# Two-layer transformer with neighbourhood attention, windowed attention and Fourier mixing branches

A Trainium2 kernel in Tile, and a series of changes to it. Each change is traced through the code, then its result is given.

The kernel streams 424 packed weight tiles: `load_to` brings each into a `raw` slot by DMA, `hi_to` makes a rounded F32R copy on ScalarE, and `lo_to` subtracts that copy from the raw tile on Vector or GpSimd. `mm3` then forms most products from three matmuls over the high and low parts, accumulating in one of 8 PSUM slots. Activations and temporaries share the 60 slots of the tag `act`, the high and low weights share the 8 slots of the tag `w`, and raw weights have 5. In `mix`, generators for projections and their evacuations are advanced by `fill` and `pieces` between steps of the attention blocks, and `ready` forces a result that a block needs. Semaphores and slot releases follow from the recorded reads and writes of each tile, and a slot is reused only after the readers of its earlier tile.

## The inputs

The reference program's inputs, by name, type and shape:

~~~text
x: float32 [1, 256, 1024]
c: float32 [1, 1024]
ctx: float32 [1, 256, 1024]
c_ctx: float32 [1024]
w_ada: float32 [2, 1024, 9216]
b_ada: float32 [2, 9216]
g_ffn1: float32 [2, 1024]
ffn1_w13: float32 [2, 1024, 5632]
ffn1_w2: float32 [2, 2816, 1024]
g_mix: float32 [2, 1024]
w_in: float32 [2, 1024, 5888]
na_bias: float32 [2, 8, 15, 31]
wa_sink: float32 [2, 8]
w_br: float32 [2, 3, 512, 1024]
w_out: float32 [2, 1024, 1024]
g_ffn2: float32 [2, 1024]
ffn2_w13: float32 [2, 1024, 5632]
ffn2_w2: float32 [2, 2816, 1024]
g_final: float32 [1024]
~~~

## The kernel

This version passes the check below. Parts that the changes do not touch are left out, as marked.

~~~python
from contextlib import ExitStack
import numpy as np
import concourse.bass as bass
from concourse import mybir
F32 = mybir.dt.float32
F32R = mybir.dt.float32r
AF = mybir.ActivationFunctionType
ALU = mybir.AluOpType
PSUM = bass.MemoryType.PSUM
D = 1024
KD = D // 128
DEPTH = 2
NLAT = 256
NCTX = 256
NT = NLAT + NCTX
DFF = 2816
KH = DFF // 2 // 128
HD = 64
GRID_W = 64
ROWS = NLAT // GRID_W
WIN_R = 8
WIN_C = 16
WINDOW = 128
O_NA_Q, O_NA_K, O_NA_V, O_FN, O_WA_Q, O_WA_K, O_WA_V, O_GATE = (
    0, 512, 1024, 1536, 2048, 2560, 2688, 2816)
EPS = 1e-6
NEG = -1e30
SUB = 8
N_SUB = 424
N_ACT = 60
TAIL = 3
FOLD = (1, 2, 3)
EARLY_GATES = 6, 12
DUES = [[0.76, 0.237, 2.231, 2.747, 2.824, 1.036, 0.573, 0.572, 1, 7.458],
        [0.8, 0.9, 1.044, 1.349, 1.9, 0.994, 0.21, 0.494, 2, 5.963]]
class Weights:
    def __init__(self, nc, src, raw_p, w_p):
        self.nc, self.src, self.raw_p, self.w_p = nc, src, raw_p, w_p
        self.order, self.pos = [], 0
        self.loaded = self.n_hi = self.n_lo = 0
        self.raw, self.hi, self.lo = {}, {}, {}
        self.on_tile = None
        self.lo_engine = nc.vector
        self.ahead = 1
    def load_to(self, n):
        while self.loaded < min(n, N_SUB):
            t = self.raw_p.tile([128, SUB * 128], F32, tag="raw", name="raw")
            self.nc.sync.dma_start(out=t, in_=self.src[self.loaded])
            self.raw[self.loaded] = t
            self.loaded += 1
    def hi_to(self, n):
        while self.n_hi < min(n, N_SUB):
            i = self.n_hi
            self.load_to(i + 1)
            wh = self.w_p.tile([128, SUB * 128], F32R, tag="w", name="wh")
            self.nc.scalar.activation(out=wh, in_=self.raw[i], func=AF.Copy)
            self.hi[i] = wh
            self.n_hi += 1
    def lo_to(self, n):
        while self.n_lo < min(n, N_SUB):
            i = self.n_lo
            self.hi_to(i + 1)
            wl = self.w_p.tile([128, SUB * 128], F32R, tag="w", name="wl")
            raw, size = self.raw.pop(i), SUB * 128
            step = size if self.lo_engine is self.nc.vector else size // 4
            for o in range(0, size, step):
                s = slice(o, o + step)
                self.lo_engine.tensor_tensor(out=wl[:, s], in0=raw[:, s], in1=self.hi[i][:, s].bitcast(F32), op=ALU.subtract)
            del raw
            self.lo[i] = wl
            self.n_lo += 1
    def align(self, n):
        while self.pos % n:
            self.next(None)
    def next(self, key, width=1):
        n, o = divmod(self.pos, SUB)
        assert o + width <= SUB
        if o == 0:
            self.hi.pop(n - 1, None)
            self.lo.pop(n - 1, None)
            self.lo_to(n + 1)
            self.hi_to(n + 1 + self.ahead)
            self.load_to(self.n_lo + 5)
        elif o == SUB // 2:
            self.lo_to(n + 1 + self.ahead)
        if self.on_tile and o % self.tile_step == 2:
            self.on_tile()
        self.order.append((key, width))
        self.pos += width
        s = slice(o * 128, (o + width) * 128)
        return self.hi[n][:, s], self.lo[n][:, s]
class Background:
    def __init__(self, em):
# ... lines 94 to 107 left out
    def load_to(self, n):
        em = self.em
        while self.n_loaded < min(n, len(self.loads)):
            t = em.raw_p.tile([128, D], F32, tag="ada", name="ada", bufs=2)
            em.nc.sync.dma_start(out=t, in_=em.d["w_ada"][self.loads[self.n_loaded]])
            self.tiles[self.n_loaded] = t
            self.n_loaded += 1
    def _sum(self, l, g, j, v, i):
        self.load_to(i + 1)
        self.em.ada_sum(self.tiles[i], l, g, j, v)
        if self.steps[self.at][0] != self._sum or self.steps[self.at][1][4] != i:
            self.tiles.pop(i)
            self.load_to(i + 3)
        return True
    def _fin(self, l, g, nv):
        self.em.ada_finish(l, g, slice(0, nv), slice(0, KD))
        self.done.add((l, g))
    def step(self, n):
        while n > 0 and self.at < len(self.steps):
            f, a = self.steps[self.at]
            self.at += 1
            if f(*a):
                n -= 1
    def need(self, l, g):
        while (l, g) not in self.done:
            self.step(1)
class Norm:
    def __init__(self, em, l, g, n, ready=None):
        self.em, self.l, self.g, self.n, self.ready = em, l, g, n, ready
        self.r, self.sums, self.u, self.hn = {}, {}, {}, {}
        self.work, self.at, self.late = {}, 0, lambda: None
        vs = range(n // 256)
        self.order = [(v, k) for v in vs for k in range(KD)]
    def stage1(self, *vs):
        em, nc = self.em, self.em.nc
        ps = em.ps()
        n = 2 * len(vs)
        for i in range(n):
            s = slice(vs[0] * 256 + i * 128, vs[0] * 256 + (i + 1) * 128)
            nc.tensor.matmul(ps[:, i:i + 1], lhsT=em.ssq[:, s], rhs=em.mean, start=True, stop=em.sq7 is None)
            if em.sq7 is not None:
                nc.tensor.matmul(ps[:, i:i + 1], lhsT=em.sq7[:, s], rhs=em.mean, start=False, stop=True)
        t, r = em.small(), em.small()
# ... lines 151 to 153 left out
        nc.scalar.activation(out=s[:, :n], in_=r[:, :n], func=AF.Sqrt)
        for i, v in enumerate(vs):
            self.sums[v] = s[:, 2 * i:2 * i + 2]
    def stage2(self, *vs):
        em = self.em
        ps = em.ps()
        for i, v in enumerate(vs):
            for j in range(2):
                c = slice(i * 256 + j * 128, i * 256 + (j + 1) * 128)
                em.nc.tensor.matmul(ps[:, c], lhsT=self.sums[v][:, j:j + 1].to_broadcast([128, 128]),
                                    rhs=em.ident, start=True, stop=True)
            self.r[v] = ps[:, i * 256:(i + 1) * 256]
    def _step(self, t):
        em, nc = self.em, self.em.nc
        sh, sc = em.mod[self.l, 3 * self.g], em.mod[self.l, 3 * self.g + 1]
        if t < len(self.order):
            v, k = self.order[t]
            s = slice(v * 256, (v + 1) * 256)
            if v == 0:
                self.u[k] = (em.act(), em.act())
            hs = em.tmp()[:, :256]
            nc.vector.scalar_tensor_tensor(out=hs, in0=self.r[v], scalar=sc[:, v, k:k + 1], in1=em.h[k][:, s],
                                           op0=ALU.mult, op1=ALU.mult)
            nc.scalar.activation(out=self.u[k][0][:, s], in_=hs, func=AF.Identity, bias=sh[:, v, k:k + 1])
            self.work[t] = hs
        if 0 <= t - 1 < len(self.order):
            v, k = self.order[t - 1]
            s = slice(v * 256, (v + 1) * 256)
            hi, lo = self.u[k]
            nc.vector.scalar_tensor_tensor(out=lo[:, s], in0=self.work.pop(t - 1), scalar=sh[:, v, k:k + 1],
                                           in1=hi[:, s].bitcast(F32), op0=ALU.add, op1=ALU.subtract)
    def _first(self, k):
        em, nc = self.em, self.em.nc
        hn, u32 = em.tmp(), em.tmp()
        nc.gpsimd.tensor_tensor(out=hn, in0=em.h[k], in1=self.first_r, op=ALU.mult)
        sh, sc = em.mod[self.l, 3 * self.g], em.mod[self.l, 3 * self.g + 1]
# ... lines 190 to 195 left out
        self.late = lambda: (nc.vector if k % 2 else nc.gpsimd).tensor_tensor(
            out=lo, in0=u32, in1=hi.bitcast(F32), op=ALU.subtract)
    def chunks(self, k):
        if self.ready:
            while self.at < min(k + 2, KD):
                late = self.late
                self._first(self.at)
                late()
                self.at += 1
                if self.at + 1 < KD:
                    self.ready(self.at + 1)
            if self.at == KD:
                self.late()
                self.late = lambda: None
            return
        while self.at < min(k + 2, len(self.order) + 1):
            if self.at < len(self.order):
                v, c = self.order[self.at]
                self.em.bg.need(self.l, 3 * self.g + 1)
                if v not in self.r:
                    self.stage1(v)
                    self.stage2(v)
            self._step(self.at)
            self.at += 1
    def all(self):
        return [self.u[k] for k in range(KD)]
class Emit:
    def __init__(self, ctx, tc, d):
        self.tc, self.nc, self.d = tc, tc.nc, d
        pool = lambda name, bufs, **k: ctx.enter_context(tc.tile_pool(name=name, bufs=bufs, **k))
        self.const = pool("const", 1)
        self.act_p = pool("act", N_ACT)
        self.raw_p = pool("raw", 5)
        self.w_p = pool("w", 8)
        self.mod_p = pool("mod", 2)
        self.sm_p = pool("sm", 4)
        self.ps_p = pool("ps", 8, space=PSUM)
        self.W = Weights(self.nc, d["ws"], self.raw_p, self.w_p)
        self.mod = {}
    def ps(self):
        return self.ps_p.tile([128, 512], F32, tag="ps", name="ps")
    def act(self):
        return self.act_p.tile([128, NT], F32R, tag="act", name="act")
    def tmp(self):
        return self.act_p.tile([128, NT], F32, tag="act", name="tmp")
    def small(self, n=4):
        return self.sm_p.tile([128, n], F32, tag="sm", name="sm", bufs=16)
    def mm3(self, ps, w, x, start, stop):
        mm = self.nc.tensor.matmul
        mm(ps, lhsT=w[0], rhs=x[0], start=start, stop=False)
        mm(ps, lhsT=w[0], rhs=x[1], start=False, stop=False)
        mm(ps, lhsT=w[1], rhs=x[0], start=False, stop=stop)
    def split(self, src, dst, scale=None):
        nc = self.nc
        hi, lo = dst
        if scale is None:
            nc.scalar.activation(out=hi, in_=src, func=AF.Copy)
            nc.vector.tensor_tensor(out=lo, in0=src, in1=hi.bitcast(F32), op=ALU.subtract)
        else:
            nc.scalar.activation(out=hi, in_=src, func=AF.Copy, scale=scale)
            nc.vector.scalar_tensor_tensor(out=lo, in0=src, scalar=scale, in1=hi.bitcast(F32),
                                           op0=ALU.mult, op1=ALU.subtract)
    def ada_sum(self, w, l, g, j, v, half=None):
        if (l, g) not in self.mod:
            self.mod[l, g] = self.mod_p.tile([128, 2, KD], F32, tag=f"mod{g}", name=f"mod{g}")
        m = self.mod[l, g][:, v, j:j + 1]
        ks = slice(0, D) if half is None else slice(half * 512, half * 512 + 512)
        self.nc.vector.tensor_tensor_reduce(out=self.dump[:, ks], in0=w, in1=self.silu_row[:, v, ks], scale=1.0,
                                            scalar=m if half else 0.0, op0=ALU.mult, op1=ALU.add, accum_out=m)
    def ada_finish(self, l, g, vs, js, src=None):
        nc = self.nc
        m = self.mod[l, g][:, vs, js]
        b = self.b_ada[:, l, g, js][:, None, :].to_broadcast(list(m.shape))
        nc.vector.tensor_tensor(out=m, in0=m if src is None else src, in1=b, op=ALU.add)
        if g in (1, 4, 7):
            gain = self.gains[:, l, g // 3, js][:, None, :].to_broadcast(list(m.shape))
            nc.vector.scalar_tensor_tensor(out=m, in0=m, scalar=1.0, in1=gain, op0=ALU.add, op1=ALU.mult)
        elif g in (2, 8):
            nc.vector.tensor_scalar(out=m, in0=m, scalar1=0.5, scalar2=None, op0=ALU.mult)
    def first_loads(self, half):
        self.first_w["scale", half] = [self.tmp() for _ in range(KD)]
        for i, t in enumerate(self.first_w["scale", half]):
            self.nc.sync.dma_start(out=t, in_=self.d["w_ada_sc"][half, i])
        yield
        for k in range(half * 4, half * 4 + 4):
            self.first_w[k] = [self.tmp() for _ in range(2)]
            for i, t in enumerate(self.first_w[k]):
                self.nc.sync.dma_start(out=t, in_=self.d["w_ada"][0, 0, k, :, i * 512:i * 512 + 512])
            if k % 2:
                self.W.load_to(min(3, k // 2 + 1))
    def first_scale(self, half):
        nc = self.nc
        ps, row, pt = self.ps(), self.tmp(), self.ps()
        for i, w in enumerate(self.first_w.pop(("scale", half))):
            nc.tensor.matmul(ps[:2, :], lhsT=self.silu_c[:, i, :], rhs=w, start=i == 0, stop=i == KD - 1)
            if i % 2:
                yield
        nc.scalar.activation(out=row[:2, :], in_=ps[:2, :], func=AF.Copy)
        for j in range(4):
            nc.tensor.matmul(pt[:, 2 * j:2 * j + 2], lhsT=row[:2, j * 128:j * 128 + 128], rhs=self.ident[:2, :2],
                             start=True, stop=True)
        if half == 0:
            self.mod[0, 1] = self.mod_p.tile([128, 2, KD], F32, tag="mod1", name="mod1")
        self.ada_finish(0, 1, slice(0, 2), slice(half * 4, half * 4 + 4),
                        pt[:, :8].rearrange("p (j v) -> p v j", v=2))
    def first_shift(self, k):
        for half, w in enumerate(self.first_w.pop(k)):
            for v in range(2):
                self.ada_sum(w, 0, 0, k, v, half)
        self.ada_finish(0, 0, slice(0, 2), slice(k, k + 1))
    def setup(self):
        nc, d = self.nc, self.d
        c = self.const
        cin = c.tile([128, KD, 2], F32, name="cin")
        nc.sync.dma_start(out=cin, in_=d["c"])
        self.silu_c = c.tile([128, KD, 2], F32, name="silu_c")
        nc.scalar.activation(out=self.silu_c, in_=cin, func=AF.Silu)
        self.ident = c.tile([128, 128], F32, name="ident")
        nc.sync.dma_start(out=self.ident, in_=d["ident"])
        rows = [self.tmp() for _ in range(4)]
        for i, t in enumerate(rows):
            nc.sync.dma_start(out=t[:1, :], in_=d["c_row"][i:i + 1])
        self.b_ada = c.tile([128, DEPTH, 9, KD], F32, name="b_ada")
        nc.sync.dma_start(out=self.b_ada, in_=d["b_ada"])
        self.gains = c.tile([128, DEPTH, 3, KD], F32, name="gains")
# ... lines 321 to 324 left out
        self.h = [c.tile([128, NT], F32, name=f"h{k}") for k in range(KD)]
# ... lines 326 to 331 left out
        self.silu_row = c.tile([128, 2, D], F32, name="silu_row")
        self.dump = c.tile([128, D], mybir.dt.bfloat16, name="dump")
        self.bg = Background(self)
        self.mean = c.tile([128, 1], F32, name="mean")
        nc.vector.memset(self.mean, 1.0 / D)
        ones = c.tile([1, 128], F32, name="ones")
        nc.vector.memset(ones, 1.0)
        self.W.lo_engine = nc.gpsimd
        for i, t in enumerate(rows):
            ps = self.ps()
# ... lines 342 to 354 left out
        norm.stage2(0, 1)
        norm.first_r = self.tmp()
        nc.scalar.activation(out=norm.first_r[:, :256], in_=norm.r[0], func=AF.Copy)
        nc.scalar.activation(out=norm.first_r[:, 256:], in_=norm.r[1], func=AF.Copy)
        self.first_shift(1)
        self.g_fin = c.tile([128, KD], F32, name="g_fin")
        self.cos = c.tile([128, NLAT], F32, name="cos")
        self.sin = c.tile([128, NLAT], F32, name="sin")
        self.masks = c.tile([128, 11, NLAT], F32, name="masks")
        nc.gpsimd.memset(self.masks[:, 10, :], 0.0)
        self.sink = c.tile([128, DEPTH, 4, 4], F32, name="sink")
        self.nsink = c.tile([128, DEPTH, 4, 4], F32, name="nsink")
        return norm
    def setup_mix(self):
        nc, d = self.nc, self.d
        nc.sync.dma_start(out=self.g_fin, in_=d["g_final"])
        nc.sync.dma_start(out=self.cos, in_=d["cos"])
        nc.sync.dma_start(out=self.sin, in_=d["sin"])
        nc.sync.dma_start(out=self.masks[:, 8:10, :], in_=d["wa_mask"])
        nc.sync.dma_start(out=self.sink, in_=d["sink"].partition_broadcast(128))
        yield
        nc.gpsimd.tensor_scalar(out=self.nsink, in0=self.sink, scalar1=-1.0, scalar2=None, op0=ALU.mult)
    def mix_loads(self, l):
        self.raw_dft = [self.tmp() for _ in range(2)]
        self.nc.sync.dma_start(out=self.raw_dft[0], in_=self.d["dft_n"])
        self.nc.sync.dma_start(out=self.raw_dft[1][:, :256], in_=self.d["dft_d"])
        self.na_bias_load(l, 0)
        self.na_bias_load(l, 1)
    def stat(self, j, lo, hi, first=False):
        nc = self.nc
        h = self.h[j][:, lo:hi]
        if j == 0:
            self.ssq, self.sq7 = self.tmp(), None
            nc.gpsimd.tensor_tensor(out=self.ssq[:, lo:hi], in0=h, in1=h, op=ALU.mult)
        elif j < KD - 1 or first:
            sq = self.tmp()[:, :hi - lo]
            if first:
                nc.scalar.activation(out=sq, in_=h, func=AF.Square)
            else:
                nc.gpsimd.tensor_tensor(out=sq, in0=h, in1=h, op=ALU.mult)
            add = nc.vector if first else nc.gpsimd
            add.tensor_tensor(out=self.ssq[:, lo:hi], in0=self.ssq[:, lo:hi], in1=sq, op=ALU.add)
        else:
            if self.sq7 is None:
                self.sq7 = self.tmp()
            nc.scalar.activation(out=self.sq7[:, lo:hi], in_=h, func=AF.Square)
    def add_to_h(self, ps, l, g, j, v):
        h = self.h[j][:, v * 256:(v + 1) * 256]
        self.nc.vector.scalar_tensor_tensor(out=h, in0=ps, scalar=self.mod[l, g][:, v, j:j + 1], in1=h,
                                            op0=ALU.mult, op1=ALU.add)
    def project_out(self, tiles, x, l, gate, n, nxt):
        kx = len(x)
        def group(j, lo, hi):
            ps = self.ps()
            for k in range(kx):
                w = self.W.next(tiles(j, k))
                self.mm3(ps[:, :hi - lo], w, (x[k][0][:, lo:hi], x[k][1][:, lo:hi]), k == 0, k == kx - 1)
            for v in range(lo // 256, hi // 256):
                self.add_to_h(ps[:, v * 256 - lo:(v + 1) * 256 - lo], l, gate, j, v)
            if nxt is not None:
                self.stat(j, lo, hi)
        tail = TAIL if nxt is not None and n == NT else 0
        for j in range(KD - tail):
            group(j, 0, n)
        for j in range(KD - tail, KD):
            group(j, 0, NLAT)
        if nxt is None:
            return
        if not tail:
            nxt.stage1(0)
            nxt.stage2(0)
        for i in range(tail):
            group(KD - tail + i, NLAT, NT)
            if i == 0:
                nxt.stage1(0)
            elif i == 1:
                nxt.stage2(0)
                nxt.chunks(3)
    def ffn(self, l, which, n, norm, nxt):
        nc, W = self.nc, self.W
        gate = 2 if which == 1 else 8
        w13, w2 = f"ffn{which}_w13", f"ffn{which}_w2"
        def swish(pa, pb):
            s = self.tmp()
            nc.scalar.activation(out=s[:, :n], in_=pa[:, :n], func=AF.Silu)
            nc.vector.tensor_tensor(out=s[:, :n], in0=s[:, :n], in1=pb[:, :n], op=ALU.mult)
            gh, gl = self.act(), self.act()
            self.split(s[:, :n], (gh[:, :n], gl[:, :n]))
            return gh, gl
        def first(passes):
            pss = [self.ps() for _ in range(4)]
            W.lo_engine = nc.gpsimd if norm.ready else nc.vector
            for vs in passes:
                lo, hi = 256 * vs[0], 256 * (vs[-1] + 1)
                for k in range(KD):
                    norm.chunks(vs[0] * KD + k + (not norm.ready))
                    if norm.ready:
                        if k == 0:
                            scale = self.first_scale(1)
                        for _ in range(2):
                            next(scale, None)
                    if vs == (0,) and n == NT:
                        if k == 2:
                            norm.stage1(1)
                        elif k == 4:
                            norm.stage2(1)
                    x = tuple(t[:, lo:hi] for t in norm.u[k])
                    for q in range(4):
                        w = W.next((w13, l, k * 128, (q % 2) * DFF + (q // 2) * 128))
                        self.mm3(pss[q][:, lo:hi], w, x, k == 0, k == KD - 1)
            W.lo_engine = nc.vector
            W.ahead = 2
            return [swish(pss[0], pss[1]), swish(pss[2], pss[3])]
        for half in range(2):
            g = []
            if half == 0:
                g = first([(0, 1)] if norm.ready else [(0,), (1,)] if n == NT else [(0,)])
                u = norm.all()
                ux = [(a[:, :n], b[:, :n]) for a, b in u]
            self.W.on_tile = lambda: self.bg.step(1)
            self.W.tile_step = 4 if l == 0 else 8
            for i in range(half * KH + len(g), (half + 1) * KH):
# ... lines 477 to 493 left out
    def project_rows(self, l, u, col, lo, hi, before=None):
# ... lines 495 to 497 left out
        for k in range(KD):
# ... lines 499 to 501 left out
            for t, ps in enumerate(pss):
                s = slice(lo + t * 128, lo + (t + 1) * 128)
                mm(ps, lhsT=u[k][0][:, s], rhs=w[0], start=k == 0, stop=False)
                mm(ps, lhsT=u[k][0][:, s], rhs=w[1], start=False, stop=False)
                mm(ps, lhsT=u[k][1][:, s], rhs=w[0], start=False, stop=k == KD - 1)
        return pss
    def split_heads(self, ps):
        out = []
        for a in range(2):
            t = self.act()
            t4 = t.rearrange("p (h s d) -> p h s d", s=2, d=HD)
            src = ps[:, a * 256:(a + 1) * 256].rearrange("p (h d) -> p h d", d=HD)
            self.split(src, (t4[:, :, 0, :], t4[:, :, 1, :]))
            out.append(t)
        return out
    def fourier(self, l, norm, n):
        nc, d = self.nc, self.d
        raw = self.raw_dft
        def lat(k):
            norm.chunks(k)
            if k == 2:
                norm.stage1(1)
            elif k == 4:
                norm.stage2(1)
        def pairs(pss):
            out = []
            for ps in pss:
                t = (self.act(), self.act())
                self.split(ps, t)
                out.append(t)
            return out
        def folded(pss):
            t, a, b = self.tmp(), self.tmp(), self.tmp()
            nc.scalar.activation(out=t, in_=pss[1], func=AF.Copy)
            nc.vector.tensor_tensor(out=a, in0=pss[0], in1=t, op=ALU.add)
            nc.vector.tensor_tensor(out=b, in0=pss[0], in1=t, op=ALU.subtract)
            return a, b
        x = self.project_rows(l, norm.u, O_FN, 0, NLAT, lat)
        norm.chunks(KD + 1)
        parts, x = x, []
        def ctx(k):
            norm.chunks(KD + k)
            if k == 5:
                x.append(folded(parts))
        if n > NLAT:
            parts = self.project_rows(l, norm.u, O_FN, NLAT, n, ctx)
        else:
            norm.chunks(2 * KD)
        yield
        x.append(folded(parts))
        self.W.lo_engine = nc.vector
        yield
        x = [pairs(t) for t in x]
        yield
        dft, = pairs(raw[:1])
        bd = (self.act(), self.act())
        self.split(raw[1][:, :256], (bd[0][:, :256], bd[1][:, :256]))
        yield
        ys, out = [], []
        def along_tokens(fc):
            fs = slice(fc * 128, (fc + 1) * 128)
            pss = []
            for s in range(n // 256):
                ps = self.ps()
                for i, t in enumerate(x[s]):
                    c = slice(i * 256, (i + 1) * 256)
                    self.mm3(ps[:, c], (t[0][:, fs], t[1][:, fs]), (dft[0][:, c], dft[1][:, c]), True, True)
                pss.append(ps)
# ... lines 570 to 576 left out
        def along_channels(fc):
            ps = self.ps()
            for s, y in enumerate(ys[fc]):
                for i in range(2):
                    b, c = slice(i * 128, (i + 1) * 128), slice(i * 256, (i + 1) * 256)
                    self.mm3(ps[:, s * 256:(s + 1) * 256], (bd[0][:, b], bd[1][:, b]),
                             (y[0][:, c], y[1][:, c]), i == 0, i == 1)
            ys[fc] = None
            f = self.act()[:, :n], self.act()[:, :n]
            self.split(ps[:, :n].rearrange("p (s e k) -> p s e k", e=2, k=128),
                       [a.rearrange("p (s k e) -> p s e k", e=2, k=128) for a in f])
            out.append(f)
# ... lines 589 to 594 left out
        yield out
    def na_bias_load(self, l, p):
        self.nc.sync.dma_start(out=self.masks[:, p % 2 * 4:p % 2 * 4 + 4, :], in_=self.d["na_bias"][l, p])
    def attention(self, makers, fill):
        nc = self.nc
        blocks = []
        def scores(b, i):
            nk, k0 = len(b["kc"]) * 128, b["kc"][0] * 128
            hp, qt = divmod(i, 2)
            qs = slice(b["q0"] + qt * 128, b["q0"] + qt * 128 + 128)
            ps = self.ps()
            q, k, k_lo = b["q"][hp], b["k"][hp], b["k"][2 + hp]
            nc.tensor.matmul(ps[:, :nk], lhsT=q[:, qs], rhs=k[:, k0:k0 + nk], start=True, stop=False)
            nc.tensor.matmul(ps[:, :nk], lhsT=q[:, qs], rhs=k_lo[:, k0:k0 + nk], start=False, stop=True)
            return ps[:, :nk]
# ... lines 610 to 622 left out
        def normalise(b, i0, i1):
            nk = len(b["kc"]) * 128
            r, s = b["r"][:, i0:i1], b["sum"][:, i0:i1]
            if b["sink"] is not None:
                nc.vector.tensor_tensor(out=s, in0=s, in1=b["es"][:, i0:i1], op=ALU.add)
                yield
            nc.vector.reciprocal(out=r, in_=s)
            yield
            for i in range(i0, i1):
                e = b["p"][i][:, :nk]
                nc.vector.tensor_scalar(out=e, in0=e, scalar1=b["r"][:, i:i + 1], scalar2=None, op0=ALU.mult)
        def transposes(b, c):
            ps = self.ps()
            for i in range(4):
                nc.tensor.transpose(ps[:, i * 128:(i + 1) * 128], b["p"][i][:, c * 128:(c + 1) * 128], self.ident)
            t = (self.act(), self.act())
            nc.scalar.activation(out=t[0], in_=ps, func=AF.Copy)
            b["pt"][c] = (t, ps)
        def small_part(b, c):
            t, ps = b["pt"][c]
            nc.vector.tensor_tensor(out=t[1], in0=ps, in1=t[0].bitcast(F32), op=ALU.subtract)
        def values(b, c):
# ... lines 645 to 654 left out
            if c == n - 1:
                b["t"] = self.tmp()
                for hp in range(2):
                    for j in range(2):
                        nc.scalar.activation(out=b["t"][hp * 64:hp * 64 + 64, j * 256:j * 256 + 256],
                                             in_=b["ps"][hp][j * 64:j * 64 + 64, :256], func=AF.Copy)
        def gather(b):
            add = nc.vector if b is blocks[-1] else nc.gpsimd
            t = b.pop("t")
            add.tensor_tensor(out=b["o"][:, b["q0"]:b["q0"] + 256], in0=t[:, :256], in1=t[:, 256:], op=ALU.add)
            b["left"]()
        def at(g, first, n):
            i, c = divmod(g - first, 4)
            if 0 <= i < len(makers):
                if n is None:
                    n = len(blocks[i]["kc"])
                if c < n:
                    return blocks[i], c
            return None
# ... lines 674 to 687 left out
            def more():
                for y in norms:
                    next(y, None)
# ... lines 691 to 714 left out
    def mix(self, l, norm, nxt):
# ... lines 716 to 727 left out
        def project(name, cols, n, evac):
            ps = self.ps()
            for k in range(KD):
                w = W.next(("w_in", l, k * 128, cols))
                self.mm3(ps[:, :n], w, (u[k][0][:, :n], u[k][1][:, :n]), k == 0, k == KD - 1)
                if k == KD - 1:
                    pending.append([evac(name, ps, n), 0])
                yield
        def stack(name, hi, lo, n):
            a, b = self.act(), self.act()
            x, y = slice(0, 64), slice(64, 128)
            if "q" in name[0]:
                moves = (a, x, hi, x), (a, y, lo, x), (b, x, lo, y), (b, y, hi, y)
                res[name] = a, b
            else:
                c, d = self.act(), self.act()
                moves = ((a, x, hi, x), (a, y, hi, x), (b, x, hi, y), (b, y, hi, y),
                         (c, x, lo, x), (c, y, lo, x), (d, x, lo, y), (d, y, lo, y))
                res[name] = a, b, c, d
            for t, i, s, j in moves:
                nc.sync.dma_start(out=t[i, :n].bitcast(F32), in_=s[j, :n].bitcast(F32))
        def plain(scale):
            def evac(name, ps, n):
                hi, lo = self.act(), self.act()
                nc.scalar.activation(out=hi[:, :n], in_=ps[:, :n], func=AF.Copy, scale=scale)
                yield
                nc.vector.scalar_tensor_tensor(out=lo[:, :n], in0=ps[:, :n], scalar=scale,
                                               in1=hi[:, :n].bitcast(F32), op0=ALU.mult, op1=ALU.subtract)
                stack(name, hi, lo, n)
            return evac
        def rope(scale):
            def evac(name, ps, n):
                t, r = self.tmp()[:, :n], self.tmp()[:, :NLAT]
                nc.scalar.activation(out=t, in_=ps[:, :n], func=AF.Copy)
                for b in range(4):
                    o = 32 * (b ^ 1)
                    nc.sync.dma_start(out=r[32 * b:32 * b + 32], in_=t[o:o + 32, :NLAT])
                yield 2
                for x, y, z, op in ((t, t, self.cos, ALU.mult), (r, r, self.sin, ALU.mult), (t, t, r, ALU.add)):
                    nc.gpsimd.tensor_tensor(out=x[:, :NLAT], in0=y[:, :NLAT], in1=z, op=op)
                yield 1
                hi, lo = self.act(), self.act()
                nc.scalar.activation(out=hi[:, :n], in_=t, func=AF.Copy, scale=scale)
                yield
                nc.vector.scalar_tensor_tensor(out=lo[:, :n], in0=t, scalar=scale, in1=hi[:, :n].bitcast(F32),
                                               op0=ALU.mult, op1=ALU.subtract)
                stack(name, hi, lo, n)
            return evac
        def raw(name, ps, n):
            if not spare:
                t = self.tmp()
                spare.extend(t[:, i:i + n] for i in range(0, NT, n))
            t = spare.pop()
            nc.scalar.activation(out=t, in_=ps[:, :n], func=AF.Copy)
            res[name] = t
            yield
        def turn(name, ps, n):
            t = self.tmp()
            nc.scalar.activation(out=t, in_=ps, func=AF.Copy)
            yield
            pt = self.ps()
            for i in range(4):
                nc.tensor.transpose(pt[:, i * 128:(i + 1) * 128], t[:, i * 128:(i + 1) * 128], self.ident)
            yield
            res[name] = self.split_heads(pt)
        def push(due, name, cols, n, evac):
            items.append((due, project(name, cols, n, evac)))
        P = DUES[l]
        for p in range(4):
            due = max(0.0, P[0] * p - P[1])
            push(due, ("nk", p), O_NA_K + 128 * p, NT, plain(1.0))
            push(due, ("nq", p), O_NA_Q + 128 * p, n, plain(0.125))
        push(P[2], "wv", O_WA_V, NT, turn)
        push(P[3], ("wk", 0), O_WA_K, NT, rope(1.0))
        for p in range(4):
            push(P[4] + P[5] * p, ("wq", p), (O_WA_Q + p * 64, O_WA_Q + (p + 4) * 64), n, rope(0.125))
            if p:
                push(P[4] + P[5] * p + P[6], ("gate", p - 1), O_GATE + (p - 1) * D, n, raw)
        n_early = EARLY_GATES[l]
        for i in range(3, n_early):
            push(P[9] + P[7] * (i - 3), ("gate", i), O_GATE + i % 3 * D + i // 3 * 128, n, raw)
        total, points = 0, [(0.0, 0)]
        for due, _ in items:
            total += KD
            if points[-1][0] == due:
                points[-1] = (due, total)
            else:
                points.append((due, total))
        done = [0]
        def pieces(n, force=False):
            for _ in range(n):
                for job in pending + later:
                    if job[1] <= clock[0] or force:
                        break
                else:
                    return
                wait = next(job[0], "end")
                if wait == "end":
                    (pending if job in pending else later).remove(job)
                else:
                    job[1] = clock[0] + (wait or 0)
        def fill(t, n=P[8]):
            k, t = total, t / per
            for (t0, s0), (t1, s1) in zip(points, points[1:]):
                if t <= t1:
                    k = round(s0 + (s1 - s0) * (t - t0) / (t1 - t0))
                    break
            if t <= 0:
                k = points[0][1]
            clock[0] += 1
            pieces(n)
            while done[0] < k:
                if next(items[0][1], 0) == 0:
                    items.pop(0)
                else:
                    done[0] += 1
        def ready(name):
            while name not in res:
                pieces(1, True)
            return res[name]
        o_na, o_wa = [], []
        def split_out(o, p):
            hi, lo = self.act()[:, :n], self.act()[:, :n]
            nc.scalar.activation(out=hi, in_=o[p][:, :n], func=AF.Copy)
            yield
            nc.vector.tensor_tensor(out=lo, in0=o[p][:, :n], in1=hi.bitcast(F32), op=ALU.subtract)
            o[p] = hi, lo
        def left(o, p, lat):
            if o is o_na and (not lat or not ctxq):
                return lambda: later.append([split_out(o, p), 0])
            return lambda: None
        def na_block(p, lat):
            def make():
                if lat:
                    o_na.append(self.tmp())
                return dict(q=ready(("nq", p)), k=ready(("nk", p)), q0=0 if lat else NLAT, o=o_na[p], sink=None,
                            kc=[0, 1, 2, 3] if lat else [2, 3], init=[3e38] * 4, left=left(o_na, p, lat),
                            after=(lambda: self.na_bias_load(l, p + 2)) if lat and p < 2 else None,
                            mask=[p % 2 * 4 + i if lat else 10 for i in range(4)],
                            v=lambda kc, hp: v_na[kc][p // 2][:, (p % 2 * 2 + hp) * 128:(p % 2 * 2 + hp + 1) * 128])
            return make
        def wa_block(p, lat):
            def make():
                if lat:
                    o_wa.append(self.tmp())
                v = ready("wv")
                return dict(q=ready(("wq", p)), k=ready(("wk", 0)), q0=0 if lat else NLAT, o=o_wa[p],
                            sink=self.sink[:, l, p, :], left=left(o_wa, p, lat), kc=[0, 1, 2, 3] if lat else [2, 3], after=None,
                            init=[self.nsink[:, l, p, i:i + 1] for i in range(4)],
                            mask=[8 + i % 2 if lat else 10 for i in range(4)],
                            v=lambda kc, hp: v[kc // 2][:, (kc % 2 * 2 + hp) * 128:(kc % 2 * 2 + hp + 1) * 128])
            return make
# ... lines 880 to 882 left out
        f = next(fourier)
        W.lo_engine = nc.gpsimd
        self.attention(makers, fill)
        W.lo_engine = nc.vector
        while pending or later:
            pieces(1, True)
        early = [ready(("gate", i)) for i in range(n_early)]
        self.merge(l, u, (o_na, f, o_wa), early, n, nxt)
    def merge(self, l, u, branches, early, n, nxt):
        nc, W = self.nc, self.W
        s32, s = [], []
        def split_s(x):
            t = (self.act(), self.act())
            self.split(x[:, :n], (t[0][:, :n], t[1][:, :n]))
            return t[0][:, :n], t[1][:, :n]
        def gates(j):
            sg = []
            for b in range(3):
                if early:
                    t = x = early.pop(0)
                else:
                    t, x = self.tmp(), self.ps()
                    for k in range(KD):
                        w = W.next(("w_in", l, k * 128, O_GATE + b * D + j * 128))
# ... lines 907 to 912 left out
        for j in range(KD):
# ... lines 914 to 918 left out
            for b in range(3):
# ... lines 920 to 924 left out
                nc.vector.tensor_tensor(out=sg[b][:, :n], in0=sg[b][:, :n], in1=ps[:, :n], op=ALU.mult)
            t = self.tmp()
            add = nc.gpsimd.tensor_tensor if j < KD - 1 else nc.vector.tensor_tensor
            add(out=t[:, :n], in0=sg[0][:, :n], in1=sg[1][:, :n], op=ALU.add)
            add(out=t[:, :n], in0=t[:, :n], in1=sg[2][:, :n], op=ALU.add)
# ... lines 930 to 933 left out
    def finish(self, norm, out):
        nc = self.nc
        for k in range(KD):
            t = self.tmp()
            nc.vector.scalar_tensor_tensor(out=t[:, :NLAT], in0=self.h[k][:, :NLAT], scalar=self.g_fin[:, k:k + 1],
                                           in1=norm.r[0], op0=ALU.mult, op1=ALU.mult)
            nc.sync.dma_start(out=out[k], in_=t[:, :NLAT])
def emit(tc, d, out):
    with ExitStack() as ctx:
# ... lines 943 to 952 left out
        e.finish(norm, out)
        assert -(-e.W.pos // SUB) == N_SUB, e.W.pos / SUB
    return e.W.order
def constants():
# ... lines 957 to 959 left out
    inv = (f(10000.0) ** (-np.arange(nf, dtype=f) / f(nf))).astype(f)
    ang = np.concatenate([(t // GRID_W).astype(f)[:, None] * inv, (t % GRID_W).astype(f)[:, None] * inv], -1)
    cos, sin = np.cos(ang).T, np.sin(ang).T
    band = np.where(np.abs(t[:, None] - t[None]) <= WINDOW, 0.0, NEG).astype(f).reshape(2, 128, NLAT)
# ... lines 964 to 978 left out
def pack(inputs, order):
# ... lines 980 to 998 left out
    inside = np.tile(inside, (ROWS, ROWS))
# ... lines 1000 to 1005 left out
    def idx(i, n):
        if isinstance(i, tuple):
            return np.concatenate([np.arange(j, j + 64) for j in i])
        return np.arange(i, i + n)
# ... lines 1010 to 1025 left out
SHAPES = {
# ... lines 1027 to 1032 left out
def kernel(**inputs):
# ... lines 1034 to 1037 left out
    d = {k: nc.dram_tensor(f"in_{k}", s, F32, kind="ExternalInput").ap() for k, s in SHAPES.items()}
    out = nc.dram_tensor("out_y", (KD, 128, NLAT), F32, kind="ExternalOutput").ap()
# ... lines 1040 to 1046 left out
~~~

## The check

Each version is built for the chip and then run in the instruction-level simulator with its race detector on. The run must end, and the outputs must be finite and agree with the reference within bounds. A version can fail by a data race (a PSUM bank conflict among them), a semaphore race, a deadlock, NaN or inf, wrong values, a read of memory that it has not written, or a refusal by the build. The simulator fills memory that was never written with NaN and refuses most reads of bytes that still belong to an earlier tile. Tile gives a tile its slot at its first write; tiles of one tag take their slots in the order in which the code first writes them, while other ready work may be reordered; a deadlock over slots is found when the kernel is built.

## Change 1, to the kernel above

~~~diff
--- before.py
+++ after.py
@@ -61,9 +61,9 @@
             i = self.n_lo
             self.hi_to(i + 1)
             wl = self.w_p.tile([128, SUB * 128], F32R, tag="w", name="wl")
-            raw, size = self.raw.pop(i), SUB * 128
-            step = size if self.lo_engine is self.nc.vector else size // 4
-            for o in range(0, size, step):
+            raw, n = self.raw.pop(i), SUB * 128
+            step = n if self.lo_engine is self.nc.vector else n // 2
+            for o in range(0, n, step):
                 s = slice(o, o + step)
                 self.lo_engine.tensor_tensor(out=wl[:, s], in0=raw[:, s], in1=self.hi[i][:, s].bitcast(F32), op=ALU.subtract)
             del raw
~~~

The change makes `lo_to` issue its off-Vector subtraction in two slices instead of four, and renames the local `size` to `n`. Two things are to be checked: whether the slices `s` together cover every column of `wl` exactly once, and whether the `while` condition `min(n, N_SUB)` uses the count passed by the caller on every pass.

On an engine other than Vector, `step` is 1024 // 2 = 512, so `o` takes 0 and 512 and the slices 0:512 and 512:1024 write each column of `wl` once. On Vector one slice of 1024 does so. The columns are covered.

`n` is also the parameter of `lo_to`. The first pass tests the caller's count; then `raw, n = self.raw.pop(i), SUB * 128` makes it 1024, and every later test of `min(n, N_SUB)` gives 424. The first call to enter the loop emits all remaining `wh` and `wl` tiles.

Pool `w` has 8 slots, which pairs 0 to 3 fill with 4 `wh` and 4 `wl`. The `wh` of tile 4 needs one of them back. Each is freed by its last matmul, and the matmuls on these tiles get them from `next`, so the code places them behind the whole run. Meanwhile raw tiles 4 to 8 fill the 5 `raw` slots, because tile 4's readers are that blocked copy and its subtraction, so tile 9's load waits too. The circle is closed.

Verdict: it deadlocks.

Result: the version deadlocked.

~~~text
DeadlockException: Deadlock detected!
Tile wh_283 (needed by I-284, InstActivation from kernel.py::56) is waiting for a slot of tag 'w' of pool 'w' (bufs=8); all of that tag's slots are held by wh_259, wh_264, wh_269, wh_276, wl_261, wl_266, wl_271, wl_278.
Tile raw_316 (needed by I-317, InstDMACopy from kernel.py::48) is waiting for a slot of tag 'raw' (without tag= or offset=, a tile's tag is its name) of pool 'raw' (bufs=5); all of that tag's slots are held by raw_281, raw_288, raw_295, raw_302, raw_309.
If the tiles on a line above must be live at the same time, raise bufs= for their tag or give some of them another tag.
  line 1040, in kernel: with tile.TileContext(nc) as tc:
~~~

## Change 2, to the kernel above

~~~diff
--- before.py
+++ after.py
@@ -21,6 +21,7 @@
 WIN_R = 8
 WIN_C = 16
 WINDOW = 128
+BIAS_W = 2 * GRID_W - 1
 O_NA_Q, O_NA_K, O_NA_V, O_FN, O_WA_Q, O_WA_K, O_WA_V, O_GATE = (
     0, 512, 1024, 1536, 2048, 2560, 2688, 2816)
 EPS = 1e-6
@@ -61,12 +62,7 @@
             i = self.n_lo
             self.hi_to(i + 1)
             wl = self.w_p.tile([128, SUB * 128], F32R, tag="w", name="wl")
-            raw, size = self.raw.pop(i), SUB * 128
-            step = size if self.lo_engine is self.nc.vector else size // 4
-            for o in range(0, size, step):
-                s = slice(o, o + step)
-                self.lo_engine.tensor_tensor(out=wl[:, s], in0=raw[:, s], in1=self.hi[i][:, s].bitcast(F32), op=ALU.subtract)
-            del raw
+            self.lo_engine.tensor_tensor(out=wl, in0=self.raw.pop(i), in1=self.hi[i].bitcast(F32), op=ALU.subtract)
             self.lo[i] = wl
             self.n_lo += 1
     def align(self, n):
~~~

The change replaces the sliced subtraction in `lo_to` with one `tensor_tensor` over the whole tile on either engine, and adds a constant `BIAS_W`. Two things are to be checked: whether the tile popped from `self.raw` keeps its slot until that subtraction has read it, and whether the single instruction writes all of `wl` before any matmul reads it through `self.lo`.

`self.raw.pop(i)` removes the dictionary entry, but the tile is an operand of the subtraction. Its accesses are the load's write, the ScalarE copy in `hi_to` and this read, and its slot is released only after all of them. `next` asks for `self.load_to(self.n_lo + 5)`, so at most raw tiles `n_lo` to `n_lo + 4` are outstanding: 5 tiles for 5 slots. Raw tile i + 5 takes a slot whose subtraction the code has already emitted, so its load waits for that read and can proceed.

`wl`, the raw tile and `self.hi[i]` are all [128, 1024] with 4-byte elements, so one `tensor_tensor` writes all 1024 columns. `self.lo[i] = wl` follows it, and `next` slices `self.lo[n]` after `self.lo_to(n + 1)`, so each matmul on a slice depends on that single write and waits for it. All three tiles lie in SBUF, which GpSimd can reach as well as Vector. `BIAS_W` is an integer, 2 * 64 - 1 = 127, computed after `GRID_W` is defined.

Verdict: it passes the check.

Result: the version passed the check.

## Change 3, to the kernel above

This one passes the check and is taken as given; a later change starts from it.

~~~diff
--- before.py
+++ after.py
@@ -768,7 +768,7 @@
                 yield 1
                 hi, lo = self.act(), self.act()
                 nc.scalar.activation(out=hi[:, :n], in_=t, func=AF.Copy, scale=scale)
-                yield
+                yield 1
                 nc.vector.scalar_tensor_tensor(out=lo[:, :n], in0=t, scalar=scale, in1=hi[:, :n].bitcast(F32),
                                                op0=ALU.mult, op1=ALU.subtract)
                 stack(name, hi, lo, n)
@@ -784,11 +784,11 @@
         def turn(name, ps, n):
             t = self.tmp()
             nc.scalar.activation(out=t, in_=ps, func=AF.Copy)
-            yield
+            yield 1
             pt = self.ps()
             for i in range(4):
                 nc.tensor.transpose(pt[:, i * 128:(i + 1) * 128], t[:, i * 128:(i + 1) * 128], self.ident)
-            yield
+            yield 1
             res[name] = self.split_heads(pt)
         def push(due, name, cols, n, evac):
             items.append((due, project(name, cols, n, evac)))
@@ -849,7 +849,7 @@
         def split_out(o, p):
             hi, lo = self.act()[:, :n], self.act()[:, :n]
             nc.scalar.activation(out=hi, in_=o[p][:, :n], func=AF.Copy)
-            yield
+            yield 1
             nc.vector.tensor_tensor(out=lo, in0=o[p][:, :n], in1=hi.bitcast(F32), op=ALU.subtract)
             o[p] = hi, lo
         def left(o, p, lat):
~~~

## Change 4, to the kernel above

~~~diff
--- before.py
+++ after.py
@@ -61,9 +61,9 @@
             i = self.n_lo
             self.hi_to(i + 1)
             wl = self.w_p.tile([128, SUB * 128], F32R, tag="w", name="wl")
-            raw, size = self.raw.pop(i), SUB * 128
-            step = size if self.lo_engine is self.nc.vector else size // 4
-            for o in range(0, size, step):
+            raw, n = self.raw.pop(i), SUB * 128
+            step = n if self.lo_engine is self.nc.vector else n // 4
+            for o in range(0, n, step):
                 s = slice(o, o + step)
                 self.lo_engine.tensor_tensor(out=wl[:, s], in0=raw[:, s], in1=self.hi[i][:, s].bitcast(F32), op=ALU.subtract)
             del raw
~~~

The change renames the local `size` in `lo_to` to `n`, keeping one slice on the Vector engine and four elsewhere. Two things are to be checked: whether the bound `min(n, N_SUB)` in the `while` condition has the caller's value on each pass, and whether the slices `s` still cover all columns of `wl`.

`next` calls `self.lo_to(n + 1)`, and that count is the parameter `n` which `while self.n_lo < min(n, N_SUB)` reads on every pass. Inside the body, `raw, n = self.raw.pop(i), SUB * 128` overwrites it with 1024. From the second pass the bound is min(1024, 424) = 424, so one call for a single tile runs to the end of the weight stream.

Off Vector, `step` is 256 and `o` takes 0, 256, 512 and 768; on Vector one slice spans 1024. Each `wl` is written completely, so this place holds.

Every pass also calls `self.hi_to(i + 1)`, so a pass takes two slots of the tag `w`. Four passes use all 8. The fifth pass's `wh` must wait for a slot of pairs 0 to 3, and first writes of one tag keep code order, so no later tile passes it. A slot of pair 0 returns after the matmuls of stream positions 0 to 7, which take their weights from `next` and are emitted behind all 424 pairs. Raw tiles 4 to 8 wait for their copies in the 5 `raw` slots, which stops the loads. The build finds a deadlock.

Verdict: it deadlocks.

Result: the version deadlocked.

~~~text
DeadlockException: Deadlock detected!
Tile wh_291 (needed by I-292, InstActivation from kernel.py::56) is waiting for a slot of tag 'w' of pool 'w' (bufs=8); all of that tag's slots are held by wh_259, wh_266, wh_273, wh_282, wl_261, wl_268, wl_275, wl_284.
Tile raw_334 (needed by I-335, InstDMACopy from kernel.py::48) is waiting for a slot of tag 'raw' (without tag= or offset=, a tile's tag is its name) of pool 'raw' (bufs=5); all of that tag's slots are held by raw_289, raw_298, raw_307, raw_316, raw_325.
If the tiles on a line above must be live at the same time, raise bufs= for their tag or give some of them another tag.
  line 1040, in kernel: with tile.TileContext(nc) as tc:
~~~

## Change 5, on top of change 3

~~~diff
--- before.py
+++ after.py
@@ -61,12 +61,7 @@
             i = self.n_lo
             self.hi_to(i + 1)
             wl = self.w_p.tile([128, SUB * 128], F32R, tag="w", name="wl")
-            raw, size = self.raw.pop(i), SUB * 128
-            step = size if self.lo_engine is self.nc.vector else size // 4
-            for o in range(0, size, step):
-                s = slice(o, o + step)
-                self.lo_engine.tensor_tensor(out=wl[:, s], in0=raw[:, s], in1=self.hi[i][:, s].bitcast(F32), op=ALU.subtract)
-            del raw
+            self.lo_engine.tensor_tensor(out=wl, in0=self.raw.pop(i), in1=self.hi[i].bitcast(F32), op=ALU.subtract)
             self.lo[i] = wl
             self.n_lo += 1
     def align(self, n):
~~~

The change replaces the sliced subtraction in `lo_to` with a single whole-tile `tensor_tensor` on whichever engine `lo_engine` names. Two things are to be checked: whether `self.hi[i].bitcast(F32)` and the popped raw tile match `wl` element for element, and whether the raw tile stays allocated until the subtraction has read it, although no local name holds it.

`hi_to` allocates `wh` as `[128, SUB * 128]` in F32R, `load_to` allocates the raw tile with that shape in F32, and `wl` has it again: 1024 columns of 4 bytes. `bitcast(F32)` changes only the type under which the bits are read, so element (p, c) of `wl` is raw minus high at the same (p, c). `self.hi_to(i + 1)` runs first in each pass, so `self.hi[i]` exists and its ScalarE write precedes this read. One instruction covers the tile on either engine, and all operands are in SBUF, which GpSimd can access.

The popped tile is passed straight to `tensor_tensor`, which records a read of it. The release of a slot depends on every recorded access: the load, the ScalarE copy and this subtraction. A Python name is not needed for that. The tag `raw` has 5 slots, and `self.load_to(self.n_lo + 5)` leaves at most tiles `n_lo` to `n_lo + 4` without an emitted subtraction. A later load that reuses a slot waits for a subtraction already in the stream, which does not depend on that load.

Verdict: it passes the check.

Result: the version passed the check.

## Change 6, on top of change 2

This one passes the check and is taken as given; later changes start from it.

~~~diff
--- before.py
+++ after.py
@@ -21,7 +21,6 @@
 WIN_R = 8
 WIN_C = 16
 WINDOW = 128
-BIAS_W = 2 * GRID_W - 1
 O_NA_Q, O_NA_K, O_NA_V, O_FN, O_WA_Q, O_WA_K, O_WA_V, O_GATE = (
     0, 512, 1024, 1536, 2048, 2560, 2688, 2816)
 EPS = 1e-6
~~~

## Change 7, on top of change 6

~~~diff
--- before.py
+++ after.py
@@ -373,8 +373,10 @@
         self.raw_dft = [self.tmp() for _ in range(2)]
         self.nc.sync.dma_start(out=self.raw_dft[0], in_=self.d["dft_n"])
         self.nc.sync.dma_start(out=self.raw_dft[1][:, :256], in_=self.d["dft_d"])
+        self.nab = [[self.tmp() for _ in range(4)] for _ in range(2)]
+        for t in self.nab[0] + self.nab[1]:
+            self.nc.gpsimd.memset(t[:, NLAT:], 0.0)
         self.na_bias_load(l, 0)
-        self.na_bias_load(l, 1)
     def stat(self, j, lo, hi, first=False):
         nc = self.nc
         h = self.h[j][:, lo:hi]
@@ -442,7 +444,7 @@
             for vs in passes:
                 lo, hi = 256 * vs[0], 256 * (vs[-1] + 1)
                 for k in range(KD):
-                    norm.chunks(vs[0] * KD + k + (not norm.ready))
+                    norm.chunks(vs[0] * KD + k)
                     if norm.ready:
                         if k == 0:
                             scale = self.first_scale(1)
~~~

The change allocates eight `nab` tiles in `mix_loads` and clears their right halves, removes `na_bias_load(l, 1)`, and passes `norm.chunks` in `first` an index without the extra step. Two things are to be checked: whether the `act` slots suffice while `self.nab` holds eight tiles, and whether `masks[:, 4:8, :]` holds pair 1's bias when its block reads it.

The eight `nab` tiles come from `self.tmp()`, so they use 8 of the 60 slots of the tag `act`. The diff gives each one access, a GpSimd memset of columns 256 to 511, and that access reads no other tile, so each slot is free again after it. The slots are not where the version breaks. The shorter index in `first` is sound too: `chunks(k)` still runs `_step(k + 1)`, which writes the low half of chunk k.

`masks` has 11 planes. Plane 10 is cleared in `setup`, planes 8 and 9 receive `wa_mask`, and `na_bias_load(l, p)` writes planes `p % 2 * 4` to `p % 2 * 4 + 3`. Planes 4 to 7 thus need an odd `p`. The call with `p` = 1 is removed; the remaining one is pair 3, loaded by the `after` hook of latent block 1 through `self.na_bias_load(l, p + 2)`.

That same block 1 names `mask` planes 4, 5, 6 and 7. In layer 0 it reads them before its own hook fills them, so it reads `masks` bytes that nothing has written. On a chip, leftover bytes would enter the scores as bias.

Verdict: it reads memory that it has not written, or goes out of bounds.

Result: the version read memory that it had not written, or went out of bounds.

~~~text
RuntimeError: Attempt to read data for sbuf tensor masks_279 (id: 82) accessed memory that's partially uninitialized
~~~
